# A change to a kernel

A Trainium2 kernel in raw Bass. Each change is traced through the code before it is run; then its result is given, and at the end why.

## The inputs

From the reference program:

~~~python
D_MODEL = 1024
BATCH = 1
SEQ = 256
DEPTH = 2
CHUNK = 64
CONV_CH = 512
CONV_WIDTH = 3
GLA_HEADS = 4
GLA_DK = 64
GLA_DV = 128
GLA_KW = GLA_HEADS * GLA_DK
GLA_VW = GLA_HEADS * GLA_DV
GATE_RANK = 16
GATE_NORMALIZER = 16.0
GATE_LOG_MIN = -1.0
MIX_WIDTH = CONV_CH + GLA_VW
IN_WIDTH = 3 * CONV_CH + 2 * GLA_KW + 2 * GLA_VW + GATE_RANK
IN_SPLITS = (
    CONV_CH,
    2 * CONV_CH,
    3 * CONV_CH,
    3 * CONV_CH + GLA_KW,
    3 * CONV_CH + 2 * GLA_KW,
    3 * CONV_CH + 2 * GLA_KW + GLA_VW,
    3 * CONV_CH + 2 * GLA_KW + 2 * GLA_VW,
)
D_FF = 2816
N_EXPERTS = 8
TOP_K = 2
D_FF_EXPERT = 2816
N_DENSE = (DEPTH + 1) // 2
N_MOE = DEPTH // 2
DEEPNORM_ALPHA = (2.0 * DEPTH) ** 0.25
DEEPNORM_BETA = (8.0 * DEPTH) ** -0.25
LN_EPS = 1e-5
RMS_EPS = 1e-6
N_A = DEPTH // 2
N_B = DEPTH - N_A
PLE_DIM = 256
FOX_HEADS = 16
FOX_HEAD_DIM = D_MODEL // FOX_HEADS
FOX_IN = 3 * D_MODEL + FOX_HEADS
FOX_GATE_BIAS = 3.0
MLA_HEADS = 16
QK_NOPE_DIM = 128
BLOCK_Q = 128
def setup_inputs(seed=0):
    out = dict(first_inputs(seed))
    for name, value in second_inputs(seed + 1).items():
        if name != "x":
            out[name + "_2"] = value
    return out
def setup_inputs(seed=0):
    import zlib
    import numpy as np
    out = dict(_drawn_inputs(seed))
    spreads = {}
    factors = {'gk_b': 8.0,
     'gla_norm_w': 5.828,
     'ple_b_gate_2': 8.0,
     'fox_b_f_2': 44.576,
     'mla_q_norm_2': 8.0,
     'kv_norm_2': 8.0}
    for name, (base, spread) in spreads.items():
        noise = np.random.default_rng([zlib.crc32(name.encode()), seed]).standard_normal(out[name].shape)
        drawn = base * np.exp(spread * noise) if base else spread * noise
        out[name] = __import__('jax').numpy.asarray(drawn.astype(out[name].dtype))
    for name, factor in factors.items():
        out[name] = (out[name] * factor).astype(out[name].dtype)
    return out
~~~

## The kernel

This version passes the check below. Parts that the changes do not touch are left out, as marked.

~~~python
from contextlib import ExitStack
from functools import partial
import numpy as np
import concourse.bass as bass
from concourse import mybir
F32 = mybir.dt.float32
F32R = mybir.dt.float32r
U32 = mybir.dt.uint32
ALU = mybir.AluOpType
ACT = mybir.ActivationFunctionType
AX = mybir.AxisListType
P = 128
S = 256
T = S // P
D = 1024
KD = D // P
# ... lines 17 to 32 left out
FF = 2816
FU = 256
NU = FF // FU
# ... lines 36 to 44 left out
VH = 128
# ... lines 46 to 59 left out
def expert_pieces():
    order = []
# ... lines 62 to 86 left out
def mixer_loads():
    order = [(4 * (c - 2) + 2 * h, 0, ("chunk", c, h)) for c in range(8) for h in range(2)]
# ... lines 89 to 93 left out
PROBS = 4
# ... lines 95 to 157 left out
        new.g, new.tg = self.g + e.get("g", 0), self.tg + e.get("tg", 0)
# ... lines 159 to 162 left out
        new.ln, new.lo = self.ln + e.get("ln", 0), self.lo + e.get("lo", 0)
# ... lines 164 to 182 left out
def build(nc, I, out):
# ... lines 184 to 209 left out
    with ExitStack() as ctx:
        def sb(name, cols, dt=F32, rows=P):
            return ctx.enter_context(nc.sbuf_tensor(name, [rows, cols], dt))
        def sem(name):
            return ctx.enter_context(nc.semaphore(name))
        G = ctx.enter_context(nc.psum_tensor("G", [P, 2, 512], F32))
        TB = ctx.enter_context(nc.psum_tensor("TB", [P, 2, 512], F32))
# ... lines 217 to 223 left out
        sg = sb("silu_gate", T * FU)
        hbuf = sb("hidden", 2 * T * FU)
        hbuf_at = nc.sbuf_base - 4 * 2 * T * FU
# ... lines 227 to 232 left out
        rout_lo = sb("router_w_lo", KD * EXPERTS, F32R)
        crowded = sb("crowded", 1, U32)
        pack = sb("pack", 2560)
        pack_at = nc.sbuf_base - 4 * 2560
        BIG = 2 * 4096
        ARENA = BIG + 15360 + 768
        arena = sb("arena", ARENA)
        arena_at = nc.sbuf_base - 4 * ARENA
        def split_tensor(name, cols, at):
# ... lines 242 to 247 stand in the diff
        packed_lo = split_tensor("packed_lo", 1024, arena_at + 4 * 7168)
        all_hi = split_tensor("all_hidden_hi", 4 * S, pack_at)
        all_lo = split_tensor("all_hidden_lo", 4 * S, pack_at + 4 * 4 * S)
        hth = split_tensor("hidden_hi", 2 * S, hT_at)
        htl = split_tensor("hidden_lo", 2 * S, hT_at + 4 * 2 * S)
        tail_hi = split_tensor("tail_hidden_hi", S, hbuf_at + 4 * T * FU)
        tail_lo = split_tensor("tail_hidden_lo", S, hbuf_at + 4 * (T * FU + S))
        piece_at = [arena_at + 4 * at for at in (*(BIG + 1024 * j for j in (6, 7, 8, 9, 10, 11, 12, 13, 2, 3, 4)), 6144)]
        w_hi = [split_tensor(f"w_hi{j}", 1024, piece_at[2 * j]) for j in range(6)]
        w_lo = [split_tensor(f"w_lo{j}", 1024, piece_at[2 * j + 1]) for j in range(6)]
# ... lines 258 to 261 left out
        kv_hi = split_tensor("latent_w_hi", KD * KV_COLS, l_at)
        kv_lo = [split_tensor("latent_w_lo0", 4 * KV_COLS, l_at + 4 * KD * KV_COLS),
                 split_tensor("latent_w_lo1", 4 * KV_COLS, arena_at + 4 * 6144)]
        gate_hi = split_tensor("gate_w_hi", 1024, arena_at + 4 * 4096)
        gate_lo = split_tensor("gate_w_lo", 1024, arena_at + 4 * 5120)
# ... lines 267 to 388 left out
        g_done = sem("g_done")
        g_read = sem("g_read")
        t_done = sem("t_done")
        t_evac = sem("t_evac")
        acc_done = sem("acc_done")
        acc_free = sem("acc_free")
        down_used = sem("down_used")
        act_ready = sem("act_ready")
# ... lines 397 to 463 left out
        s_attn = sem("attn_params_loaded")
        s_ple = sem("ple_params_loaded")
        ple_turned = sem("ple_embeddings_turned")
        ple_turned_read = sem("ple_embeddings_turned_read")
        s_out = sem("out_stored")
        hi_ready = sem("hi_ready")
        lo_ready = sem("lo_ready")
# ... lines 471 to 476 stand in the diff
        moe_silu = sem("moe_silu_ready")
        moe_product = sem("moe_product_ready")
        moe_turned = sem("moe_hidden_turned")
        moe_hi = sem("moe_hidden_hi_ready")
        moe_lo = sem("moe_hidden_lo_ready")
        moe_packed = sem("moe_packed_out_ready")
        moe_scattered = sem("moe_scattered")
# ... lines 484 to 514 left out
        def up_pieces(c, j):
            if isinstance(c, int) and c == 0:
                return j + 1
            return c * 6 + (j - 1)
# ... lines 519 to 576 left out
        def _(sp):
# ... lines 578 to 640 left out
            for index, (kind, arg, n, _) in enumerate(steps):
# ... lines 642 to 659 left out
                elif kind == "ffn":
                    gate, up, dn = swiglu(arg)
# ... lines 662 to 690 left out
                elif kind == "moe":
                    gates, ups, dns = I["moe_w_gate"][0], I["moe_w_up"][0], I["moe_w_down"][0]
                    sp.wait_ge(ada_used, ADA_ROWS * DEPTH)
                    def load_piece(p, at):
# ... lines 695 to 707 left out
                        else:
                            part = (gates if what == "gate" else ups)[2 * p + e]
# ... lines 710 to 747 left out
        def _(pe):
# ... lines 749 to 759 left out
            def mm(o, lhsT, rhs, start, stop):
                return nc.tensor.matmul(o, lhsT, rhs, start=start, stop=stop, skip_group_check=True)
# ... lines 762 to 778 left out
            def attention(n, g0, tg0, norm0, scores_of, vcols, first_piece):
                filled = [j for j, _, _ in bank_filled(vcols)]
                for i in range(GROUPS + 3):
# ... lines 782 to 792 left out
                    if i >= 3:
# ... lines 794 to 803 left out
                        order = [(k, b) for k in range(len(heads)) for b in range(t + 1)] if vcols == VH else \
# ... lines 805 to 817 left out
            uhv = uh[:, :].rearrange("p (k s) -> p k s", k=KD)
# ... lines 819 to 903 left out
            def fox_head(n, turn):
                def values(t, which, q):
                    if t == 0:
                        pe.wait_ge(*((lo_ready, n.lo + q + 1) if which == "weight_low" else (hi_ready, n.lo + q + 1)))
                    if q % 2 == 0:
                        if which == "low":
                            pe.wait_ge(t_evac, n.tg - 3 + 2 * t + q // 2)
                        else:
                            pe.wait_ge(act_ready, n.act - 4 + 2 * t + q // 2 + 1)
# ... lines 913 to 933 left out
            def run_ple(n, arg, embeddings, turn):
                def gates(c, t, passes, pieces):
                    for which in passes:
                        for q in pieces:
                            p = 4 * c + q
                            pe.wait_ge(*((lo_ready, n.lo + p + 1) if which == "weight_low" else (hi_ready, n.lo + p + 1)))
                            if c == 0 and q % 2 == 0:
                                if which == "low":
                                    pe.wait_ge(t_evac, n.tg - 3 + 2 * t + q // 2)
                                else:
                                    pe.wait_ge(act_ready, n.act - 4 + 2 * t + q // 2 + 1)
# ... lines 945 to 975 left out
            def run(n, units, walk, past, first_of, last_of, fresh_acc):
                def up(j, c):
                    for q in range(4):
                        pe.wait_ge(lo_ready, past * 6 + up_pieces(c, q) + n.lo)
                        if q == 0:
                            open_g((c + past) * 2 + (n.g + 1))
                        hi = w_hi[q][:, :].rearrange("p (k c) -> p k c", k=2)
                        lo = w_lo[q][:, :].rearrange("p (k c) -> p k c", k=2)
                        for kk in range(2):
                            k = 2 * q + kk
                            for t in range(T):
                                last = mm3(G[:, t, :], uhv[:, k, tok(t)], ulv[:, k, tok(t)], hi[:, kk, :], lo[:, kk, :],
                                           k == 0, k == KD - 1)
                                if k == KD - 1:
                                    last.then_inc(g_done, 1)
                        if q < 3:
                            last.then_inc(up_used, 1)
                def down_product(j, c):
                    if j in first_of:
                        pe.wait_ge(acc_free, fresh_acc(j))
                    for f in range(2):
                        pe.wait_ge(lo_ready, past * 6 + down_pieces(c, f, units) + n.lo)
                        hi, lo = w_hi[4 + f], w_lo[4 + f]
                        for t in range(T):
                            for half in range(2):
                                cols = slice(half * 512, half * 512 + 512)
                                last = mm3(A[:, 2 * t + half, :], hthv[:, f, tok(t)], htlv[:, f, tok(t)],
                                           hi[:, cols], lo[:, cols], j in first_of and f == 0, j in last_of and f == 1)
                        last.then_inc(down_used if f else down0_used, 1)
                def last_down_product():
                    for f in range(2):
                        pe.wait_ge(lo_ready, past * 6 + down_pieces(units - 1, f, units) + n.lo)
                    for t in range(T):
# ... lines 1009 to 1013 left out
                        last.then_inc(down_used if t else down0_used, 1)
                def turn(j, c):
                    tg = (c + past) + n.tg
                    pe.wait_ge(g_read, (c + past) * 2 + (n.g + 2))
                    open_t(tg)
                    for f in range(2):
                        for t in range(T):
                            last = nc.tensor.transpose(TB[:, (n.tg + j) % 2, f * S + t * P:f * S + (t + 1) * P],
                                                       hid[:, 0, t, tok(f)], ident)
                    last.then_inc(t_done, 1)
                def step(j, c):
                    up(j, c)
                    if j:
                        pe.wait_ge(t_evac, (c + past) + n.tg)
# ... lines 1028 to 1030 left out
                pe.wait_ge(t_evac, past + (n.tg + units))
                last_down_product()
            def run_dense(n, second_half, latent, late):
                def up_part(j, c, q, t):
                    hi = w_hi[q][:, :].rearrange("p (k c) -> p k c", k=2)
                    lo = w_lo[q][:, :].rearrange("p (k c) -> p k c", k=2)
                    for kk in range(2):
                        k = 2 * q + kk
                        last = mm3(G[:, t, :], uhv[:, k, tok(t)], ulv[:, k, tok(t)], hi[:, kk, :], lo[:, kk, :],
                                   k == 0, k == KD - 1)
                    return last
                def up(j, c):
                    for q in range(4):
                        pe.wait_ge(lo_ready, up_pieces(c, q) + n.lo)
                        if q == 0:
                            open_g(c * 2 + (n.g + 1))
                        hi = w_hi[q][:, :].rearrange("p (k c) -> p k c", k=2)
                        lo = w_lo[q][:, :].rearrange("p (k c) -> p k c", k=2)
                        for kk in range(2):
                            k = 2 * q + kk
                            for t in range(T):
                                last = mm3(G[:, t, :], uhv[:, k, tok(t)], ulv[:, k, tok(t)], hi[:, kk, :], lo[:, kk, :],
                                           k == 0, k == KD - 1)
                                if k == KD - 1:
# ... lines 1055 to 1060 stand in the diff
                        k = 2 * q + kk
                        last = mm(G[:, t, :], act[:, k, tok(t)], w[:, kk, :], start and k == 0, stop and k == KD - 1)
                    return last
                def first_rounded(t, q):
                    if t == 0:
                        pe.wait_ge(hi_ready, n.lo + q + 1)
                        if q == 0:
                            open_g(n.g + 1)
                    if q % 2 == 0:
                        pe.wait_ge(act_ready, n.act - 4 + 2 * t + q // 2 + 1)
                    first_pass(t, q, uhv, w_hi, start=True)
                def first_low(t, q):
                    if q % 2 == 0:
                        pe.wait_ge(t_evac, n.tg - 3 + 2 * t + q // 2)
                    return first_pass(t, q, ulv, w_hi, stop=t == 1)
                def first_weight_low(t, q):
                    if t == 0:
                        pe.wait_ge(lo_ready, n.lo + q + 1)
                    last = first_pass(t, q, uhv, w_lo, stop=t == 0)
                    if t == 0 and q == 3:
                        last.then_inc(g_done, 1)
                def latent_product(t):
# ... lines 1083 to 1085 left out
                    for which in range(3):
                        for k in range(KD):
                            if k % 4 == 0:
                                if which == 2:
                                    pe.wait_ge(t_evac, n.tg - 3 + 2 * t + k // 4)
                                else:
                                    pe.wait_ge(act_ready, n.act - 4 + 2 * t + k // 4 + 1)
# ... lines 1093 to 1096 left out
                def first_up():
                    if latent:
                        latent_product(0)
                    for q in range(4):
                        first_rounded(0, q)
                    for q in range(4):
                        first_low(0, q)
                    for q in range(0 if latent else 2 if late else 4):
                        first_weight_low(0, q)
                    if second_half:
                        second_half()
                    if latent:
                        latent_product(1)
                        for q in range(4):
                            first_weight_low(0, q)
                    for q in range(4):
                        if late and q == 2:
                            first_weight_low(0, 2)
                            first_weight_low(0, 3)
                        first_rounded(1, q)
                        first_weight_low(1, q)
                        first_low(1, q).then_inc(g_done if q == 3 else up_used, 1)
                def down_part(f, t, hi, lo, start, stop):
                    for half in range(2):
                        cols = slice(half * 512, half * 512 + 512)
# ... lines 1122 to 1128 stand in the diff
                            pe.wait_ge(kv_read, T)
                    for f in range(2):
                        pe.wait_ge(lo_ready, down_pieces(c, f, NU) + n.lo)
# ... lines 1132 to 1137 stand in the diff
                    open_t(tg)
                    for f in range(2):
                        for t in range(T):
                            last = nc.tensor.transpose(TB[:, (n.tg + j) % 2, f * S + t * P:f * S + (t + 1) * P],
                                                       hid[:, 0, t, tok(f)], ident)
                    last.then_inc(t_done, 1)
                def turn_tile(t):
                    pe.wait_ge(g_read, (NU - 1) * 2 + (n.g + t + 1))
                    tg = n.tg + NU - 1 + t
                    open_t(tg)
                    for f in range(2):
                        last = nc.tensor.transpose(TB[:, tg % 2, f * S + t * P:f * S + (t + 1) * P], hid[:, 0, t, tok(f)],
                                                   ident)
                    last.then_inc(t_done, 1)
                def tail():
                    last = NU - 1
                    def up_pieces_of(t, pieces):
                        for q in pieces:
                            if t == 0:
                                pe.wait_ge(lo_ready, up_pieces(last, q) + n.lo)
# ... lines 1158 to 1162 left out
                            elif t:
                                done.then_inc(up_used, 1)
                    def last_down(f, t):
                        hi, lo = (hthv[:, f, tok(0)], htlv[:, f, tok(0)]) if t == 0 else \
                            (tail_hi[:, tok(f)], tail_lo[:, tok(f)])
                        pe.wait_ge(lo_ready, down_pieces(last, f, NU) + n.lo)
# ... lines 1169 to 1174 left out
                    pe.wait_ge(t_evac, last + n.tg)
                    for f in range(2):
                        pe.wait_ge(lo_ready, down_pieces(last - 1, f, NU) + n.lo)
                        down_part(f, 0, w_hi[4 + f], w_lo[4 + f], False, False)
                    turn_tile(0)
                    up_pieces_of(1, range(2, 4))
                    pe.wait_ge(t_evac, n.tg + NU)
                    last_down(0, 0)
                    turn_tile(1)
                    last_down(1, 0).then_inc(tile0_summed, 1)
                    for f in range(2):
                        down_part(f, 1, w_hi[4 + f], w_lo[4 + f], False, False) \
                            .then_inc(down_used if f else down0_used, 1)
                    pe.wait_ge(t_evac, n.tg + NU + 1)
                    for f in range(2):
                        last_down(f, 1).then_inc(down_used if f else down0_used, 1)
                def step(j, c):
# ... lines 1192 to 1202 stand in the diff
                    at = PIECE_AT[kind, e, u, q]
                    pe.wait_ge(lo_ready, n.lo + p * PAIR + at + 1)
                    for kk in range(2):
                        k = 2 * q + kk
                        row = e * 1024 + k * P
                        last = mm3(G[:, bank, :], uh[:, row:row + P], ul[:, row:row + P],
                                   w_hi[at % RING][:, kk * 512:(kk + 1) * 512], w_lo[at % RING][:, kk * 512:(kk + 1) * 512],
                                   k == 0, k == KD - 1)
                    last.then_inc(moe_used, 1)
                def down_product(p, e, u, between=None):
                    pe.wait_ge(moe_lo, p * 2 * UNITS + e * UNITS + u + 1)
                    if u == 0 and p:
                        pe.wait_ge(moe_added, 2 * (2 * p + e - 1))
                    for q in range(unit_chunks(u)):
                        if between:
                            between(q)
                        at = PIECE_AT["down", e, u, q]
                        pe.wait_ge(lo_ready, n.lo + p * PAIR + at + 1)
                        for half in range(2):
                            cols = slice(half * 512, half * 512 + 512)
                            last = mm3(A[:, 2 * e + half, :], hth[:, tok(q)], htl[:, tok(q)], w_hi[at % RING][:, cols],
                                       w_lo[at % RING][:, cols], u == 0 and q == 0, u == UNITS - 1 and q == 1)
                        last.then_inc(moe_used, 1)
                def turn(p, e, u):
                    unit = p * 2 * UNITS + e * UNITS + u
                    pe.wait_ge(moe_product, unit + 1)
                    if unit > 1:
                        pe.wait_ge(moe_lo, unit - 1)
                    if e == 0 and u == 3:
                        pe.wait_ge(moe_back, p + 1)
                    for f in range(unit_chunks(u)):
                        last = nc.tensor.transpose(TB[:, unit % 2, tok(f)], gated[:, unit % 2, tok(f)], ident)
                    last.then_inc(moe_turned, 1)
# ... lines 1236 to 1302 left out
                for p in range(PAIRS):
# ... lines 1304 to 1327 left out
                    def between(q):
                        if q == 2:
                            turn(p, 1, UNITS - 1)
                        if p < PAIRS - 1:
                            gather(p + 1, q)
# ... lines 1333 to 1336 left out
            def run_all(n, i):
# ... lines 1338 to 1347 left out
                def down_product(e, u):
                    pe.wait_ge(moe_lo, i * (2 * UNITS) + (e * UNITS + u + 1))
                    if e and u == 0:
                        pe.wait_ge(moe_added, i * 2 + 1)
                    for q in range(unit_chunks(u)):
                        at = PIECE_AT["down", e, u, q]
                        pe.wait_ge(lo_ready, i * PAIR + (n.lo + at + 1))
                        for t in range(T):
                            for half in range(2):
                                cols = slice(half * 512, half * 512 + 512)
                                rows = slice(q * S + t * P, q * S + t * P + P)
                                last = mm3(A[:, 2 * t + half, :], all_hi[:, rows], all_lo[:, rows], w_hi[at % RING][:, cols],
                                           w_lo[at % RING][:, cols], u == 0 and q == 0, u == UNITS - 1 and q == 1)
                        last.then_inc(moe_used, 1)
                def turn(e, u):
                    pe.wait_ge(moe_product, i * (2 * UNITS) + (e * UNITS + u + 1))
                    for f in range(unit_chunks(u)):
                        for t in range(T):
                            last = nc.tensor.transpose(TB[:, f // 2, (f % 2) * S + t * P:(f % 2) * S + t * P + P],
                                                       gated[:, t, tok(f)], ident)
                    last.then_inc(moe_turned, 1)
# ... lines 1369 to 1415 left out
            for index, (kind, arg, n, before) in enumerate(steps):
# ... lines 1417 to 1450 left out
                elif kind == "trs8":
# ... lines 1452 to 1454 left out
                    first = n.src - (2 if before == "mod" and index in tied else 1)
# ... lines 1456 to 1493 left out
                elif kind == "gla":
# ... lines 1495 to 1575 left out
                    def between(c, q):
# ... lines 1577 to 1660 left out
                elif kind == "fox":
# ... lines 1662 to 1686 left out
                    linear(n, 6, uhv, ulv, 2, open_banks(n), linear_bank, g_done, True, turned=(1, 2, 3, 4),
                           between=gate_products, first=1)
# ... lines 1689 to 1738 left out
        def _(act):
# ... lines 1740 to 1759 left out
            def attention(n, m, tg0, max0, fox):
                banks = bank_filled(FOX_D if fox else VH)
                for i in range(GROUPS + 5):
                    if 2 <= i < GROUPS + 2:
                        evac(tg0 + i - 2, pbT[:, i % 2])
                    if i < GROUPS:
# ... lines 1766 to 1768 left out
                        for k, h in enumerate(heads):
                            part = probs[:, i % PROBS, k * cols:(k + 1) * cols]
# ... lines 1771 to 1796 left out
            def rounder(n, past, third_free, by_tile=False):
                def piece(j, c, q):
# ... lines 1799 to 1810 left out
                    else:
# ... lines 1812 to 1817 left out
                        else:
                            if n.d or j:
                                act.wait_ge(down_used if q == 5 else down0_used, (c + past) + n.d)
                            to = w_hi[q]
                    nc.scalar.activation(to[:, :], raw, ACT.Copy).then_inc(hi_ready, 1)
                return piece
            def run_packed(n, next_piece):
                def round_piece(p, at):
# ... lines 1826 to 1828 left out
                    nc.scalar.activation(w_hi[at % RING][:, :], raw, ACT.Copy).then_inc(hi_ready, 1)
                def silu(p, e, u, bank, cols):
                    unit = p * 2 * UNITS + e * UNITS + u
                    if unit:
                        act.wait_ge(moe_product, unit)
                    nc.scalar.activation(sg[:, 0:cols], G[:, bank, 0:cols], ACT.Silu).then_inc(moe_silu, 1)
                def turned(p, e, u):
                    unit = p * 2 * UNITS + e * UNITS + u
                    cols = unit_chunks(u) * P
                    act.wait_ge(moe_turned, unit + 1)
                    nc.scalar.activation(hth[:, 0:cols], TB[:, unit % 2, 0:cols], ACT.Copy).then_inc(moe_hi, 1)
# ... lines 1840 to 1895 left out
            def run_all(n, i):
                def round_piece(at):
# ... lines 1898 to 1901 left out
                    nc.scalar.activation(w_hi[at % RING][:, :], raw, ACT.Copy).then_inc(hi_ready, 1)
# ... lines 1903 to 1915 left out
                def turned(e, u):
                    act.wait_ge(moe_turned, i * (2 * UNITS) + (e * UNITS + u + 1))
                    for b in range(unit_chunks(u) // 2):
                        last = nc.scalar.activation(all_hi[:, b * 512:(b + 1) * 512], TB[:, b, :], ACT.Copy)
                    last.then_inc(moe_hi, 1)
# ... lines 1921 to 1928 left out
            def run_dense(n, tail, late):
                piece = dense_rounder(n)
                def silu(c, t):
                    act.wait_ge(g_done, c * 2 + (n.g + t + 1))
                    nc.scalar.activation(sgt[:, t, :], G[:, t, 0:FU], ACT.Silu).then_inc(act_ready, 1)
                def turned(j, c):
                    act.wait_ge(t_done, c + (n.tg + 1))
                    nc.scalar.activation(hth[:, :], TB[:, (n.tg + j) % 2, :], ACT.Copy).then_inc(act_ready, 1)
                def turned_tile(t):
                    tg = n.tg + NU - 1 + t
                    act.wait_ge(t_done, tg + 1)
# ... lines 1940 to 1942 left out
                    nc.scalar.activation(to, TB[:, tg % 2, :].rearrange("p (f s) -> p f s", f=2)[at], ACT.Copy) \
                        .then_inc(act_ready, 1)
                def step(j, c):
                    if j == 0:
# ... lines 1947 to 1953 left out
                        turned(j, c)
# ... lines 1955 to 1959 left out
                    if j == NU - 1:
                        silu(c, 0)
# ... lines 1962 to 1965 left out
                            tail(1)
                        turned_tile(0)
                        if tail:
                            tail(2)
                        silu(c, 1)
                        if tail:
                            tail(3)
                        turned_tile(1)
# ... lines 1974 to 1982 stand in the diff
                nc.scalar.activation(flat(dst), G[:, g % 2, 0:cols], ACT.Copy).then_inc(g_read, 1)
            def kv_read(n, c):
                g = n.g + 12 * c
                act.wait_ge(g_read, g)
                for h in range(8):
                    read_bank(g + h, knT[:, 8 * c + h, :], S)
                for q in range(2):
                    for t in range(T):
                        read_bank(g + 8 + 2 * q + t, vtok[:, t, (2 * c + q) * 512:(2 * c + q + 1) * 512], 512)
            def latent_squares(t):
                act.wait_ge(kv_done, t + 1)
                nc.scalar.activation(sg[:, t * KVLORA:(t + 1) * KVLORA], A[:, t, 0:KVLORA], ACT.Square,
                                     accum_out=ssq[:, t, 0:1]).then_inc(kv_squared, 1)
            def ple_piece(n, p):
                w = n.w + p // 4
                act.wait_ge((wide_full2 if p % 4 > 1 else wide_full)[w % RW], NEED_WIDE * (w // RW + 1))
                if p in (4, 5, 6):
                    act.wait_ge(down_used, n.d)
# ... lines 2001 to 2015 left out
            for index, (kind, arg, n, before) in enumerate(steps):
                if kind == "start":
                    act.wait_ge(c_turned, 1)
                    nc.scalar.activation(condT, TB[:, 0, 0:KD], ACT.Silu).then_inc(cond_ready, 1)
                elif kind == "ada":
                    act.wait_ge(s_low, 16 * (arg + 1))
                    nc.scalar.activation(low_hi[:, :], low_raw, ACT.Copy).then_inc(gla_low_hi, 1)
                elif kind == "modT":
                    for i in range(4):
                        act.wait_ge(mod_done, KD * arg + 2 * i + 2)
                        nc.scalar.activation(uh[:, 2 * i * S:(2 * i + 2) * S], flat(area(4096, KD, S)[:, 2 * i:2 * i + 2, :]),
                                             ACT.Copy).then_inc(mod_high, 1)
                    linear(split_early(index)[1], range(2))
                elif kind == "trs8":
# ... lines 2030 to 2038 left out
                    if next_kind == "ple":
                        act.wait_ge(ple_turned, plan[index + 1][1] + 1)
                        nc.scalar.activation(flat(pT), G[:, 1, :], ACT.Copy).then_inc(ple_turned_read, 1)
                    groups = 2
                    dst = uh[:, :].rearrange("p (k s) -> p k s", k=4 * groups)
                    for i in range(T * groups):
                        t, j = turn_order(i, groups, before)
                        act.wait_ge(t_done, n.tg + i + 1)
                        nc.scalar.activation(dst[:, 4 * j:4 * j + 4, t * P:(t + 1) * P],
                                             TB[:, (n.tg + i) % 2, :].rearrange("p (k s) -> p k s", k=4), ACT.Copy) \
                            .then_inc(act_ready, 1)
# ... lines 2050 to 2054 left out
                elif kind in ("out1", "out2"):
                    chunks = 2 if kind == "out1" else 4
                    for p in range(2, 4 * chunks):
# ... lines 2058 to 2068 left out
                        nc.scalar.activation(out_tiles(chunks, c, q)[0][:, :],
                                             wide[w % RW][:, q * 1024:(q + 1) * 1024], ACT.Copy).then_inc(hi_ready, 1)
                elif kind == "tr8":
                    if plan[index + 1][0] == "mla":
                        kv_read(n, 0)
                    for i in range(2 * T):
                        t, j = divmod(i, 2)
                        act.wait_ge(t_done, n.tg + i + 1)
                        nc.scalar.activation(uT[:, 4 * j:4 * j + 4, t * P:(t + 1) * P],
                                             TB[:, (n.tg + i) % 2, :].rearrange("p (k s) -> p k s", k=4), ACT.Copy) \
                            .then_inc(t_evac, 1)
                elif kind == "gla":
# ... lines 2081 to 2098 left out
                    nc.scalar.activation(glowT[0:RANK, :], G[0:RANK, 0, 0:S], ACT.Copy).then_inc(gla_low_T, 1)
                    for p in range(2, 24):
# ... lines 2101 to 2109 left out
                        if p == 9:
                            for bank, dst in enumerate((gqT, gkT)):
                                act.wait_ge(gla_turned, 2 * arg + bank + 1)
                                nc.scalar.activation(flat(dst), A[:, bank, :], ACT.Copy).then_inc(gla_turns, 1)
# ... lines 2114 to 2117 left out
                        if p == 21:
                            for t in range(T):
                                act.wait_ge(g_done, n.g + 8 + t + 1)
                                nc.scalar.activation(proj[:, t, C_G:C_G + VW], gla_bank(4, t), ACT.Silu).then_inc(gla_silu, 1)
                    act.wait_ge(g_done, n.g + 12)
                    if arg == 0:
                        act.wait_ge(s_rout, 16)
                        nc.scalar.activation(rout_hi[:, :], routw[:, :], ACT.Copy).then_inc(rout_hi_ready, 1)
# ... lines 2126 to 2189 left out
                elif kind == "ple":
                    def open_gate(t, c):
                        act.wait_ge(g_read, n.g + 2 * c + t + 1)
                        half = gt[:, t, c * 512:(c + 1) * 512]
                        gate = nc.scalar.activation(half, half, ACT.Sigmoid)
# ... lines 2195 to 2298 left out
        def _(dve):
# ... lines 2300 to 2328 left out
            def attention(n, m, g0, tg0, max0, act0, fox):
                banks = bank_filled(FOX_D if fox else VH)
                mask = con[:, CONST_COLS["open"][0]:CONST_COLS["causal"][1]]
                for i in range(GROUPS + 5):
                    if i < GROUPS:
# ... lines 2334 to 2338 left out
                        part = probs[:, i % PROBS].rearrange("p (h s) -> p h s", h=len(heads))
# ... lines 2340 to 2361 left out
            def weights(j, act0):
# ... lines 2363 to 2365 left out
                part = probs[:, j % PROBS].rearrange("p (h s) -> p h s", h=size)
# ... lines 2367 to 2435 left out
            def run_packed(n, next_rest, norm):
# ... lines 2437 to 2440 left out
                def product(p, e, u, up, cols):
                    unit = p * 2 * UNITS + e * UNITS + u
                    dve.wait_ge(moe_silu, unit + 1)
                    V.scalar_tensor_tensor(out=gated[:, unit % 2, 0:cols], in0=sg[:, 0:cols], scalar=slot_w[:, e:e + 1],
                                           in1=up, op0=ALU.mult, op1=ALU.mult).then_inc(moe_product, 1)
                def turned(p, e, u):
                    unit = p * 2 * UNITS + e * UNITS + u
                    cols = unit_chunks(u) * P
                    dve.wait_ge(moe_hi, unit + 1)
                    V.tensor_tensor(htl[:, 0:cols], TB[:, unit % 2, 0:cols], hth[:, 0:cols].bitcast(F32),
                                    ALU.subtract).then_inc(moe_lo, 1)
                def add(p, e, t, bank):
                    first = p == 0 and e == 0
# ... lines 2454 to 2538 left out
            def run_all(n, i):
                def rest(at):
                    dve.wait_ge(hi_ready, i * PAIR + (n.lo + at + 1))
                    V.tensor_tensor(w_lo[at % RING][:, :], raw_piece(n, at)[0], w_hi[at % RING][:, :].bitcast(F32),
                                    ALU.subtract).then_inc(lo_ready, 1)
                def product(e, u, at, cols):
                    dve.wait_ge(moe_silu, i * (2 * UNITS) + (e * UNITS + u + 1))
                    for t in range(T):
                        last = V.scalar_tensor_tensor(out=gated[:, t, 0:cols], in0=gated[:, t, 0:cols],
                                                      scalar=route[:, t, bass.ds(i * 2 + e, 1)], in1=G[:, t, at:at + cols],
                                                      op0=ALU.mult, op1=ALU.mult)
                    last.then_inc(moe_product, 1)
                def turned(e, u):
                    dve.wait_ge(moe_hi, i * (2 * UNITS) + (e * UNITS + u + 1))
                    for b in range(unit_chunks(u) // 2):
                        cols = slice(b * 512, (b + 1) * 512)
                        last = V.tensor_tensor(all_lo[:, cols], TB[:, b, :], all_hi[:, cols].bitcast(F32), ALU.subtract)
                    last.then_inc(moe_lo, 1)
# ... lines 2557 to 2580 left out
            def run_dense(n, tail, after_first, dense, late):
                piece = resters(n, NU, 0, True)
                def product(c, t, behind=0):
                    dve.wait_ge(act_ready, c * 3 + (n.act + t + 1 + behind))
                    V.tensor_tensor(hid[:, 0, t, :], sgt[:, t, :], G[:, t, FU:2 * FU], ALU.mult).then_inc(g_read, 1)
                def turned(j, c):
                    dve.wait_ge(act_ready, c * 3 + (n.act + 3))
                    V.tensor_tensor(htl[:, :], TB[:, (n.tg + j) % 2, :], hth[:, :].bitcast(F32), ALU.subtract) \
                        .then_inc(t_evac, 1)
                def turned_tile(t):
                    tg = n.tg + NU - 1 + t
                    dve.wait_ge(act_ready, n.act + 3 * NU - 1 + 2 * t)
# ... lines 2593 to 2596 left out
                    V.tensor_tensor(lo, TB[:, tg % 2, :].rearrange("p (f s) -> p f s", f=2)[at], hi.bitcast(F32),
                                    ALU.subtract).then_inc(t_evac, 1)
                def step(j, c):
                    if j == 0:
# ... lines 2601 to 2610 left out
                        if dense:
                            for part in range(4):
                                late_norm(0, part // 2, part % 2)
# ... lines 2614 to 2618 left out
                    if j == NU - 1:
                        product(c, 0)
# ... lines 2621 to 2624 left out
                        turned_tile(0)
                        if tail:
                            tail(1)
                            tail(2)
                        product(c, 1, 1)
                        if tail:
                            tail(3)
                        turned_tile(1)
# ... lines 2633 to 2641 stand in the diff
                if kind == "ffn":
                    for k in (2 * q, 2 * q + 1):
                        resters(m, NU, 0, True)(0, 0, k)
                elif kind == "ple":
                    ple_rest(m, q)
                elif kind == "fox":
                    fox_rest(m, q)
                elif kind:
                    linear_rest(m, 0, q)
            def fox_rest(n, p):
                hi, lo = fox_tiles(p)
                dve.wait_ge(hi_ready, n.lo + p + 1)
                V.tensor_tensor(lo[:, :], wide[n.w % RW][:, p * 1024:(p + 1) * 1024], hi[:, :].bitcast(F32), ALU.subtract) \
                    .then_inc(lo_ready, 1)
            def ple_rest(n, p):
                hi, lo = ple_tiles(p)
                dve.wait_ge(hi_ready, n.lo + p + 1)
                V.tensor_tensor(lo[:, :], wide[(n.w + p // 4) % RW][:, p % 4 * 1024:(p % 4 + 1) * 1024], hi[:, :].bitcast(F32),
                                ALU.subtract).then_inc(lo_ready, 1)
            def ple_gate(n, c, t):
                dve.wait_ge(g_done, n.g + 2 * c + t + 1)
                V.tensor_tensor(gt[:, t, c * 512:(c + 1) * 512], ple_bank(n, c, t), bgate[:, c * 512:(c + 1) * 512],
                                ALU.add).then_inc(g_read, 1)
            def lower_half(kind, n, i, groups, before=None):
# ... lines 2666 to 2668 left out
                dve.wait_ge(act_ready, n.act + i + 1)
                V.tensor_tensor(lo[at], TB[:, (n.tg + i) % 2, :].rearrange("p (k s) -> p k s", k=4),
                                hi[at].bitcast(F32), ALU.subtract).then_inc(t_evac, 1)
            def modulate_turned(l):
# ... lines 2673 to 2675 left out
                V.tensor_scalar(mod_cols[:, 2:4], rows[:, 2:4], 1.0, None, ALU.add).then_inc(ada_cols, 1)
# ... lines 2677 to 2679 left out
                def times_plus(k):
                    V.tensor_scalar(whole[:, k, :].rearrange("p (t s) -> p t s", t=T),
                                    A[:, k // 4:4:2, k % 4 * P:(k % 4 + 1) * P],
                                    mod_cols[:, 2 + k // 4, k % 4:k % 4 + 1], mod_cols[:, k // 4, k % 4:k % 4 + 1],
                                    ALU.mult, ALU.add).then_inc(mod_done, 1)
# ... lines 2685 to 2696 left out
            def fold(n):
# ... lines 2698 to 2701 left out
                V.tensor_tensor(mod[:, 3, :], mod[:, 3, :], mod[:, 0, :], ALU.add).then_inc(norm_folded, 1)
                V.scalar_tensor_tensor(out=mod[:, 4, :], in0=mod[:, 4, :], scalar=1.0, in1=lnp[:, 0:D],
                                       op0=ALU.add, op1=ALU.mult).then_inc(norm_folded, 1)
            def folded(n, t, row):
# ... lines 2706 to 2709 left out
                V.scalar_tensor_tensor(out=src[:, t, :], in0=src[:, t, :], scalar=rstd[:, t, 0:1], in1=mod[:, row, :],
                                       op0=ALU.mult, op1=ALU.add).then_inc(src_ready, 2)
            def residual(arg, n, before, t):
# ... lines 2713 to 2719 left out
                if before == "ffn":
                    dve.wait_ge(*((down_used, n.d) if t else (tile0_summed, n.d // NU)))
                if how in ("mod", "gate"):
# ... lines 2723 to 2727 left out
                    else:
                        if t:
                            ple_gate(steps[index - 1][2], 1, 1)
                        dve.wait_ge(act_ready, n.act - 1 + t)
# ... lines 2732 to 2738 left out
            def moments(arg, t):
# ... lines 2740 to 2743 left out
                V.tensor_scalar(ve[:, t, 0:1], mv[:, t, 1:2], (4.0 if arg[0] == "half" else 1.0) * LN_EPS, None,
                                ALU.add).then_inc(dve_ready, 1)
            def normalize(n, t):
# ... lines 2747 to 2750 left out
                V.scalar_tensor_tensor(out=xt, in0=xt, scalar=rstd[:, t, 0:1], in1=lnp[:, D:2 * D],
                                       op0=ALU.mult, op1=ALU.add).then_inc(src_ready, 1)
# ... lines 2753 to 2819 left out
            for index, (kind, arg, n, before) in enumerate(steps):
# ... lines 2821 to 2833 left out
                elif kind == "gla":
# ... lines 2835 to 2893 left out
                    def between(c, q):
# ... lines 2895 to 3141 left out
~~~

## The check

Each version is built for the chip and then run in the instruction-level simulator with its race detector on. The run must end, and the outputs must be finite and agree with the reference within bounds. A version can fail by a data race, a semaphore race, a deadlock, NaN or inf, wrong values, a read of memory that it has not written, or a refusal by the build. The simulator fills memory that was never written with NaN and refuses most reads of bytes that still belong to an earlier tile. The race detector takes semaphore waits and drains, with what follows from them, as order. Queue order serves between TensorE's matmuls and transposes, except in the row-tile case below; on another engine it does not order a compute instruction's write after an earlier compute instruction's read, whatever the distance. It also counts as data races, when nothing orders them, two engines on one PSUM bank and 32-partition quadrant, reads included; two matmuls from different row tiles of one tiling mode into one bank and quadrant; and two Pool instructions in which different Q7 cores both read or both write the same 16 partitions, the cores being counted from each operand's start partition. A wait on an engine's compute instruction covers its earlier compute instructions. Most reads of SBUF or PSUM bytes last written under another tensor's name are refused, padding included.

## Change 1, to the kernel above

~~~diff
--- before.py
+++ after.py
@@ -242,6 +242,7 @@
             return nc.alloc_sbuf_tensor_at(name, [P, cols], F32R, offset=at)
         uh = split_tensor("u_hi", KD * S, arena_at)
         ul = split_tensor("u_lo", KD * S, arena_at + 4 * 2048)
+        uhl = split_tensor("u_hi_and_lo", 2 * KD * S, arena_at)
         pick = split_tensor("pick", 2 * S, pack_at)
         put_back = split_tensor("put_back", 2 * S, pack_at + 4 * 2 * S)
         packed_hi = split_tensor("packed_hi", 1024, pack_at + 4 * 1536)
@@ -471,6 +472,9 @@
         up_used = sem("up_used")
         down0_used = sem("down0_used")
         tile0_summed = sem("ffn_tile0_summed")
+        gate_added = sem("ffn_gate_parts_added")
+        gate_open = sem("ffn_gate_of_features_ready")
+        gated_ready = sem("ffn_gated_features_ready")
         moe_full = [sem(f"moe_full{j}") for j in range(WIDE_RING)]
         moe_down_full = [sem(f"moe_down_full{j}") for j in range(DOWN_RING)]
         moe_used = sem("moe_piece_used")
@@ -1055,6 +1059,26 @@
                                     last.then_inc(g_done, 1)
                         if q < 3:
                             last.then_inc(up_used, 1)
+                def up_by_feature(j, c):
+                    both = uhl[:, :].rearrange("p (h k s) -> p k h s", h=2, k=KD)
+                    for q in range(4):
+                        pe.wait_ge(lo_ready, up_pieces(c, q) + n.lo)
+                        if q == 0:
+                            pe.wait_ge(g_read, c * 2 + n.g)
+                            pe.wait_ge(t_evac, 2 + n.tg)
+                        for kk in range(2):
+                            k = 2 * q + kk
+                            for f in range(2):
+                                for part, bank in enumerate((G, TB)):
+                                    cols = slice(kk * 512 + part * FU + f * P, kk * 512 + part * FU + f * P + P)
+                                    mm(bank[:, f, :].rearrange("p (h s) -> p h s", h=2), w_hi[q][:, cols], both[:, k], k == 0, False)
+                                    last = mm(bank[:, f, 0:S], w_lo[q][:, cols], uhv[:, k, :], False, k == KD - 1)
+                                    if k == KD - 1 and part:
+                                        last.then_inc(g_done, 1)
+                                    if k == KD - 1 and not part and f == 0:
+                                        last.then_inc(t_done, 1)
+                        if q < 3:
+                            last.then_inc(up_used, 1)
                 def first_pass(t, q, act, weights, start=False, stop=False):
                     w = weights[q][:, :].rearrange("p (k c) -> p k c", k=2)
                     for kk in range(2):
@@ -1122,7 +1146,7 @@
                         last = mm3(A[:, 2 * t + half, :], hthv[:, f, tok(t)], htlv[:, f, tok(t)], hi[:, cols], lo[:, cols],
                                    start, stop)
                     return last
-                def down_product(j, c):
+                def down_product(j, c, between=None):
                     if j == 0:
                         pe.wait_ge(acc_free, n.free)
                         if latent:
@@ -1132,6 +1156,8 @@
                         for t in range(T):
                             last = down_part(f, t, w_hi[4 + f], w_lo[4 + f], j == 0 and f == 0, False)
                         last.then_inc(down_used if f else down0_used, 1)
+                        if f == 0 and between:
+                            between()
                 def turn(j, c):
                     tg = c + n.tg
                     pe.wait_ge(g_read, c * 2 + (n.g + 2))
@@ -1192,11 +1218,13 @@
                     if j == NU - 1:
                         tail()
                         return
-                    first_up() if j == 0 else up(j, c)
-                    if j:
-                        pe.wait_ge(t_evac, c + n.tg)
-                        down_product(j - 1, c - 1)
-                    turn(j, c)
+                    if j == 0:
+                        first_up()
+                        turn(j, c)
+                        return
+                    up(j, c) if j == 1 else up_by_feature(j, c)
+                    pe.wait_ge(t_evac, c + n.tg)
+                    down_product(j - 1, c - 1, partial(turn, j, c) if j == 1 else None)
                 roll(pe, NU, step)
             def run_packed(n):
                 def up_piece(p, kind, e, u, q, bank):
@@ -1974,9 +2002,23 @@
                         return
                     piece(j + 1, c + 1, 0)
                     piece(j + 1, c + 1, 1)
-                    silu(c, 0)
-                    silu(c, 1)
-                    turned(j, c)
+                    if j == 1:
+                        silu(c, 0)
+                        silu(c, 1)
+                        turned(j, c)
+                        return
+                    by_feature(c)
+                def by_feature(c):
+                    first = n.d // NU * (NU - 3) - 1
+                    act.wait_ge(g_done, c * 2 + (n.g + 2))
+                    nc.scalar.activation(sg[:, :].rearrange("p (f s) -> p f s", f=2), G[:, :, S:2 * S], ACT.Copy).then_inc(act_ready, 1)
+                    act.wait_ge(t_evac, c + n.tg)
+                    nc.scalar.activation(hbuf[:, 0:2 * S].rearrange("p (f s) -> p f s", f=2), TB[:, :, S:2 * S], ACT.Copy) \
+                        .then_inc(act_ready, 1)
+                    act.wait_ge(gate_added, c + first)
+                    nc.scalar.activation(sg[:, :], sg[:, :], ACT.Silu).then_inc(gate_open, 1)
+                    act.wait_ge(gated_ready, c + first)
+                    nc.scalar.activation(hth[:, :], hbuf[:, 0:2 * S], ACT.Copy).then_inc(act_ready, 1)
                 roll(act, NU, step)
             def read_bank(g, dst, cols):
                 act.wait_ge(g_done, g + 1)
@@ -2633,9 +2675,24 @@
                         return
                     piece(j + 1, c + 1, 0)
                     piece(j + 1, c + 1, 1)
-                    product(c, 0)
-                    product(c, 1)
-                    turned(j, c)
+                    if j == 1:
+                        product(c, 0)
+                        product(c, 1)
+                        turned(j, c)
+                        return
+                    by_feature(c)
+                def by_feature(c):
+                    first = n.d // NU * (NU - 3) - 1
+                    gate, up_rows = (v.rearrange("p (f s) -> p f s", f=2) for v in (sg[:, :], hbuf[:, 0:2 * S]))
+                    dve.wait_ge(act_ready, c * 3 + (n.act + 1))
+                    V.tensor_tensor(gate, G[:, :, 0:S], gate, ALU.add).then_inc(gate_added, 1)
+                    dve.wait_ge(act_ready, c * 3 + (n.act + 2))
+                    V.tensor_tensor(up_rows, TB[:, :, 0:S], up_rows, ALU.add).then_inc(g_read, 2)
+                    dve.wait_ge(gate_open, c + first)
+                    dve.wait_ge(g_read, c * 2 + (n.g + 2))
+                    V.tensor_tensor(up_rows, up_rows, gate, ALU.mult).then_inc(gated_ready, 1)
+                    dve.wait_ge(act_ready, c * 3 + (n.act + 3))
+                    V.tensor_tensor(htl[:, :], hbuf[:, 0:2 * S], hth[:, :].bitcast(F32), ALU.subtract).then_inc(t_evac, 1)
                 roll(dve, NU, step)
             def early_rest(index, q):
                 kind, m = split_early(index)
~~~

### Trace

1. The hunks, in order.
   - A tensor `uhl` ("u_hi_and_lo", 4096 columns) is placed at `arena_at`, over `uh` and `ul`.
   - Three semaphores are added: `gate_added`, `gate_open`, `gated_ready`.
   - PE gains `up_by_feature`: reads `uhl`, `uh`, `w_hi`, `w_lo`; writes both banks of G and of TB; increments `g_done` twice, `t_done` once, `up_used` three times.
   - `down_product` gains `between`, called after f = 0.
   - PE `step`: j = 0 does `first_up` and `turn`; j = 1 does `up`, then `down_product` with `turn` inside; j = 2..9 do `up_by_feature`, then `down_product`, with no `turn`.
   - ACT and DVE keep `silu`/`product`/`turned` at j = 1 and run `by_feature` afterwards, over `sg`, `hbuf[:, 0:512]`, `hth`, `htl`.

2. Are the shapes and operands of `up_by_feature` legal? `both[:, k]` is [128, 2, 256] with a step of 2048 between halves, so 512 moving columns. `bank[:, f, :]` is 512 fp32, one bank. The stationary slice has 128 columns: kk·512 + part·256 + f·128 stays within 1024. ACT and DVE read PSUM, and each DVE `tensor_tensor` has at most one PSUM input. These operands fit.

3. Are the accumulation flags right? Each (bank, f) gets its `start` matmul at k = 0, over all 512 columns. The `w_lo` matmul then adds into columns 0:256, and the four groups lie in four different banks. No group clears another's bits. The sum hi·hi + lo·hi sits in columns 0:256 and the u_lo part in 256:512; `by_feature` adds the two.

4. Do the counts agree? At c = 2, with bases zero, `g_done` goes from 4 to 6 and ACT waits for 6. `act_ready` stands at 6; the copies make 7 and 8, and DVE waits for 7 and 8; the `hth` copy makes 9 and DVE waits for 9. `g_read` goes from 4 to 6 in one increment of 2, `t_evac` from 2 to 3, `t_done` from 2 to 3. `first` is -1, so `gate_added`, `gate_open` and `gated_ready` are awaited at 1. At c = 9 they are awaited at 8, and NU - 3 = 8 units use them. The arithmetic is consistent.

5. Is TB free when `up_by_feature` starts? At c = 2 the wait `t_evac` ≥ 2 covers both earlier turns. At c = 3 `g_read` ≥ 6 follows DVE's TB read, and that instruction waited for ACT's TB copy through `act_ready` ≥ 8. G is covered the same way. The constant 2 in that wait therefore suffices.

6. Is `sg` or `hbuf` overwritten early? At c = 3 the ACT copy into `sg` follows ACT's own wait on `gated_ready` 1, after DVE's last read of the gate. The copy into `hbuf` waits for `t_evac` ≥ 3, after DVE's `htl` subtract read it. At c = 2 the same wait is `t_evac` ≥ 2, and the evacuation of turn 1 follows that transpose's read of `hid`. Those two buffers are ordered.

7. What protects `hth` at j = 1? Formerly PE ran all of `down_product(0, 0)` and only then `turn(1, 1)`. ACT's `act.wait_ge(t_done, c + (n.tg + 1))` in `turned` therefore covered every read of the old `hth`. Now the order on PE is the f = 0 products, then `turn(1, 1)` with its `t_done` increment, then the f = 1 products.

   The f = 1 products read `hthv[:, 1, tok(t)]` and `htlv[:, 1, tok(t)]`, features of unit 0. ACT's `turned(1, 1)` starts at `t_done` ≥ 2 and writes `hth[:, :]`, all 512 columns, including that half. A wait on `t_done` covers PE instructions up to the transpose; the f = 1 matmuls come after it.

8. Could another ACT wait supply that order? `silu` waits on `g_done`, and `turned` on `t_done` alone. The rounder has `act.wait_ge(down_used if q == 5 else down0_used, (c + past) + n.d)`, while the calls for q = 4 and 5 in `run_dense` are in lines left out.

   The printed counts limit them: `up_pieces` gives 1..4 for c = 0, 5..8 for c = 1 and 11..14 for c = 2, so unit 0's two down pieces are numbers 9 and 10, before unit 2's pieces 0 and 1. Rounding unit 0's down weights cannot wait for `down_product(0)` to end, since that product needs them. Unit 1's down weights are numbers 15 and 16, after unit 2's four up pieces (11..14). At j = 1 ACT has issued only pieces 0 and 1 of unit 2 ahead of `silu`, so a wait on `down_used` ≥ 1 has not been met by then. If one did stand there, the run would hang instead: PE would be held in `turn` on `g_read`, short of the f = 1 increment. No order serves both.

9. Is `htl` exposed as well? DVE's `turned(1, 1)` waits only for `act_ready` ≥ n.act + 6, which follows ACT's copy, and writes `htl[:, :]` while the f = 1 products read it. The same gap appears.

10. What of j = 2? `t_done` and `g_done` are now incremented inside `up_by_feature(2)`, before `down_product(1, 1)`. ACT's `hth` write in `by_feature` waits on `g_done`, `t_evac` ≥ 2, `gate_added` and `gated_ready`. None is downstream of `down_product(1)`, which reads `hth`. The overwrite is unordered here too, and recurs up to j = 9.

11. Who writes `uhl` under its name? ACT writes `uh[:, :]` in the printed branches; the writers of `ul` sit in partly omitted helpers; no printed line writes `u_hi_and_lo`. The check refuses most reads of bytes last written under another tensor's name, so `both[:, k]` looks like a second fault, first met at j = 2. PE reaches that read only after `t_evac` ≥ 2, which needs ACT's and DVE's `turned(1, 1)`, the writes of steps 7 and 9. The race is therefore met earlier.

12. Weighing. The Trainium skill's architecture page says the engines run in parallel and order themselves only through semaphores, so nothing orders ACT's write of `hth` against PE's f = 1 reads. That is present on every schedule of the first dense layer's unit 1. The aliased read at unit 2 comes next and would be reported first only if race reports come late. The forecast is a data race on `hth`, with `htl` beside it.

Verdict before the run: it fails with a data race (chance of passing: 4 in 100).

### Result

The version read memory that it had not written, or went out of bounds.

~~~text
RuntimeError: Attempt to read data for sbuf tensor u_hi_and_lo_51 (id: 26) accessed memory that's potentially conflicting with
  - u_hi_49 (line 242, 
~~~

## Trying a fix

Step 11 names this fault: `u_hi_and_lo_51` is `uhl`, read through `both[:, k]`; `u_hi_49`, to which line 242 belongs, is `uh`. The message is cut there. Reads must use `uhv` and `ulv`. Steps 7 to 10 leave `hth` overwrites needing `down_used`.

~~~diff
--- before.py
+++ after.py
@@ -243,5 +243,4 @@
         uh = split_tensor("u_hi", KD * S, arena_at)
         ul = split_tensor("u_lo", KD * S, arena_at + 4 * 2048)
-        uhl = split_tensor("u_hi_and_lo", 2 * KD * S, arena_at)
         pick = split_tensor("pick", 2 * S, pack_at)
         put_back = split_tensor("put_back", 2 * S, pack_at + 4 * 2 * S)
@@ -1061,5 +1060,4 @@
                             last.then_inc(up_used, 1)
                 def up_by_feature(j, c):
-                    both = uhl[:, :].rearrange("p (h k s) -> p k h s", h=2, k=KD)
                     for q in range(4):
                         pe.wait_ge(lo_ready, up_pieces(c, q) + n.lo)
@@ -1072,5 +1070,6 @@
                                 for part, bank in enumerate((G, TB)):
                                     cols = slice(kk * 512 + part * FU + f * P, kk * 512 + part * FU + f * P + P)
-                                    mm(bank[:, f, :].rearrange("p (h s) -> p h s", h=2), w_hi[q][:, cols], both[:, k], k == 0, False)
+                                    mm(bank[:, f, 0:S], w_hi[q][:, cols], uhv[:, k, :], k == 0, False)
+                                    mm(bank[:, f, S:2 * S], w_hi[q][:, cols], ulv[:, k, :], False, k == KD - 1)
                                     last = mm(bank[:, f, 0:S], w_lo[q][:, cols], uhv[:, k, :], False, k == KD - 1)
                                     if k == KD - 1 and part:
@@ -2006,4 +2005,5 @@
                         silu(c, 0)
                         silu(c, 1)
+                        act.wait_ge(down_used, c + n.d)
                         turned(j, c)
                         return
@@ -2019,4 +2019,5 @@
                     nc.scalar.activation(sg[:, :], sg[:, :], ACT.Silu).then_inc(gate_open, 1)
                     act.wait_ge(gated_ready, c + first)
+                    act.wait_ge(down_used, c + n.d)
                     nc.scalar.activation(hth[:, :], hbuf[:, 0:2 * S], ACT.Copy).then_inc(act_ready, 1)
                 roll(act, NU, step)
~~~

Each half is now read under the name that wrote it. The single `start` at k = 0 clears the whole bank's bits, so the first `ulv` product overwrites columns 256:512. Waiting for `down_used` ≥ c + n.d puts each `hth` copy, and through `act_ready` each `htl` write, after the previous unit's products. PE needs pieces 15 and 16 before unit 2's wait is met; both precede it, so no deadlock is expected. Left-out ordering in the tail remains the main risk. Chance of passing: 77 in 100.

The patched version passed the check.

The run confirms that the refused read is gone; it was not made on a chip. The patch cures it and gives up the shared 512-column moving operand: each high-weight product is now two of 256. "Reads must use `uhv` and `ulv`" is too strong, since the rule asks only for the name last written. That pieces 15 and 16 come first rests partly on left-out calls. The `down_used` waits were not tested alone.

## Why change 1 failed

The deciding rule is the check's: most reads of bytes last written under another tensor's name are refused. Before the change, every printed PE read of these bytes went through `uh` or `ul`, the names of their writers. Only the checker objects here: the `uhl` operand addressed exactly those bytes. The unordered `hth` overwrite is separate; the architecture page calls unsynchronised concurrent access a real hazard, so it could harm a chip.

The trace in hindsight. Step 11 found the real cause but ranked it second. It rightly placed the race earlier in the program; step 12 went on to assume that the race would also be the first thing reported. Nothing printed says when race reports appear. The refused read is certain once unit 2 is reached. Step 2 passed the operands without asking under which name the bytes were written.

The race of steps 7, 9 and 10 stands by the printed waits, though no run reported it. In the patched version `act.wait_ge(down_used, c + n.d)` precedes ACT's `hth` copies at j = 1 and from j = 2 to 9, and DVE's `htl` write follows them through `act_ready`. Step 8's "No order serves both" holds only for a wait ahead of `silu`: placed after both `silu` calls, it lets DVE's products raise `g_read`, PE finish `turn`, and the f = 1 products follow.

To carry over. When a change reads bytes through another tensor placed over them, check under which name those bytes were last written; this check refuses most such reads even where address and data agree.
